# A change to a kernel

A Trainium2 kernel in Tile for eight cores. Each change is traced through the code before it is run; then its result is given, and at the end why.

## The inputs

From the reference program:

~~~python
D_MODEL = 1024
BATCH = 1
SEQ = 512
DEPTH = 2
D_MIX = D_MODEL
HEAD_DIM = 64
H_FOX = 6
FOX_W = H_FOX * HEAD_DIM
CONV_GROUPS = 4
CONV_W = CONV_GROUPS * HEAD_DIM
CONV_K = 3
H_MLA = 6
Q_LORA = 256
KV_LORA = 256
QK_NOPE = 64
QK_ROPE = 32
V_DIM = 64
MLA_W = H_MLA * V_DIM
N_OUT_HEADS = D_MIX // HEAD_DIM
IN_W = 3 * FOX_W + H_FOX + 3 * CONV_W + Q_LORA + KV_LORA + QK_ROPE
ROPE_THETA = 10000.0
Q_BLOCK = 128
D_FF = 2816
N_EXPERTS = 8
TOP_K = 2
D_EXPERT = 3584
MOE_BLOCK = 128
N_DENSE = (DEPTH + 1) // 2
N_MOE = DEPTH // 2
ALPHA = (2 * DEPTH) ** 0.25
BETA = (8 * DEPTH) ** -0.25
LN_EPS = 1e-5
RMS_EPS = 1e-6
kernel_name = 'hybrid_fox_conv_mla_deepnorm_moe'
_drawn_inputs = setup_float32
def setup_float32(seed: int = 0) -> dict:
    key = jax.random.key(0)
    ks = jax.random.split(key, 24)
    def nrm(k, shape, scale):
        return jax.random.normal(k, shape, jnp.float32) * scale
    return {
        'x': nrm(ks[0], (BATCH, SEQ, D_MODEL), 1.0),
        'c': nrm(ks[1], (BATCH, D_MODEL), 1.0),
        'w_mod': nrm(ks[2], (DEPTH, D_MODEL, 6 * D_MODEL), 0.3 * D_MODEL ** -0.5),
        'b_mod': nrm(ks[3], (DEPTH, 6 * D_MODEL), 0.02),
        'w_in': nrm(ks[4], (DEPTH, D_MODEL, IN_W), D_MODEL ** -0.5),
        'b_fgate': jnp.linspace(1.0, 5.0, H_FOX, dtype=jnp.float32)[None, :] + nrm(ks[5], (DEPTH, H_FOX), 0.1),
        'w_conv': nrm(ks[6], (DEPTH, CONV_K, CONV_W), CONV_K ** -0.5),
        'q_norm_g': 1.0 + nrm(ks[7], (DEPTH, Q_LORA), 0.02),
        'kv_norm_g': 1.0 + nrm(ks[8], (DEPTH, KV_LORA), 0.02),
        'w_uq': nrm(ks[9], (DEPTH, Q_LORA, H_MLA * (QK_NOPE + QK_ROPE)), Q_LORA ** -0.5),
        'w_ukv': nrm(ks[10], (DEPTH, KV_LORA, H_MLA * (QK_NOPE + V_DIM)), KV_LORA ** -0.5),
        'head_norm_g': 1.0 + nrm(ks[11], (DEPTH, D_MIX), 0.02),
        'w_o': nrm(ks[12], (DEPTH, D_MIX, D_MODEL), BETA * D_MIX ** -0.5),
        'ln1_g': 1.0 + nrm(ks[13], (DEPTH, D_MODEL), 0.02),
        'ln1_b': nrm(ks[14], (DEPTH, D_MODEL), 0.02),
        'ln2_g': 1.0 + nrm(ks[15], (DEPTH, D_MODEL), 0.02),
        'ln2_b': nrm(ks[16], (DEPTH, D_MODEL), 0.02),
        'ffn_w_gate': nrm(ks[17], (N_DENSE, D_MODEL, D_FF), D_MODEL ** -0.5),
        'ffn_w_up': nrm(ks[18], (N_DENSE, D_MODEL, D_FF), D_MODEL ** -0.5),
        'ffn_w_down': nrm(ks[19], (N_DENSE, D_FF, D_MODEL), BETA * D_FF ** -0.5),
        'router_w': nrm(ks[20], (N_MOE, D_MODEL, N_EXPERTS), D_MODEL ** -0.5),
        'exp_w_gate': nrm(ks[21], (N_MOE, N_EXPERTS, D_MODEL, D_EXPERT), D_MODEL ** -0.5),
        'exp_w_up': nrm(ks[22], (N_MOE, N_EXPERTS, D_MODEL, D_EXPERT), D_MODEL ** -0.5),
        'exp_w_down': nrm(ks[23], (N_MOE, N_EXPERTS, D_EXPERT, D_MODEL), BETA * D_EXPERT ** -0.5),
    }
def setup_float32(seed=0):
    import zlib
    import numpy as np
    out = dict(_drawn_inputs(seed))
    spreads = {}
    factors = {'q_norm_g': 8.0, 'kv_norm_g': 5.372, 'head_norm_g': 4.138}
    for name, (base, spread) in spreads.items():
        noise = np.random.default_rng([zlib.crc32(name.encode()), seed]).standard_normal(out[name].shape)
        drawn = base * np.exp(spread * noise) if base else spread * noise
        out[name] = jnp.asarray(drawn.astype(out[name].dtype))
    for name, factor in factors.items():
        out[name] = (out[name] * factor).astype(out[name].dtype)
    return out
def setup_inputs():
    return {k: jnp.asarray(v).astype(jnp.bfloat16) for k, v in setup_float32(0).items()}
~~~

## The kernel

This version passes the check below. Parts that the changes do not touch are left out, as marked.

~~~python
import numpy as np
from concourse import mybir
from concourse.dve_ops import TENSOR_MUL_SAT
import concourse.bass as bass
F32 = mybir.dt.float32
F16 = mybir.dt.float16
BF16 = mybir.dt.bfloat16
I32 = mybir.dt.int32
U32 = mybir.dt.uint32
ACT = mybir.ActivationFunctionType
ALU = mybir.AluOpType
AX = mybir.AxisListType
# ... lines 13 to 15 left out
def input_shard_spec():
    return {
        "x": (None, CORES, None),
        "w_mod": (None, None, CORES),
        "ffn_w_gate": (None, None, CORES),
        "ffn_w_up": (None, None, CORES),
        "ffn_w_down": (None, CORES, None),
        "exp_w_gate": (None, None, None, CORES),
        "exp_w_up": (None, None, None, CORES),
        "exp_w_down": (None, None, CORES, None),
# ... lines 26 to 34 stand in the diff
    base[64:128, 192:256] = 1.0 / 64
    for p in range(3):
        for a in range(2):
            for j in range(3):
                base[32 * j + 2 * p + a, 256 + p * 128 + a * 64:256 + p * 128 + (a + 1) * 64] = 1.0
    mask = np.zeros((8, 128, 512), np.float32)
    for r in range(8):
        q = r * 64 + np.arange(64)
        m = np.where(np.arange(512)[None, :] <= q[:, None], 0.0, -1e30)
        mask[r, 0:64] = m
        mask[r, 64:128] = m
    inv = 10000.0 ** (-np.arange(0, 32, 2, dtype=np.float32) / np.float32(32))
    ang = np.arange(512, dtype=np.float32)[None, :] * inv[:, None].astype(np.float32)
    cos, sin = np.cos(ang), np.sin(ang)
    rope = np.zeros((8, 32, 2, 64), np.float32)
    for r in range(8):
        s = slice(r * 64, r * 64 + 64)
        rope[r, 0:16, 0] = cos[:, s]
        rope[r, 16:32, 0] = cos[:, s]
        rope[r, 0:16, 1] = sin[:, s]
        rope[r, 16:32, 1] = sin[:, s]
    sio = np.zeros((8, 64, 128), np.float32) + 128 * np.arange(8)[:, None, None] + np.arange(128)
    return base, mask.astype(np.float32), rope.astype(np.float32), sio.astype(np.float32)
def kernel(tc, ins, outs):
    nc = tc.nc
    pid = nc.partition_id()
    base_np, mask_np, rope_np, sio_np = _tables()
    t_base = nc.inline_tensor(base_np, name="tbase")
    t_mask = nc.inline_tensor(mask_np, name="tmask")
    t_rope = nc.inline_tensor(rope_np, name="trope")
    t_sio = nc.inline_tensor(sio_np, name="tsio")
    from contextlib import ExitStack
    with ExitStack() as st:
# ... lines 68 to 73 stand in the diff
        sp = st1.enter_context(tc.sbuf_pool(name="small", bufs=1))
        sp2 = st1.enter_context(tc.sbuf_pool(name="small2", bufs=2))
        def big():
            return eb.tile([128, 11264], BF16, name="eb", tag="eb")
        def ps(shape, dt=F32):
            return pp.tile(shape, dt, tag="ps", name="ps")
        mm = nc.tensor.matmul
        SYNC = mybir.DependencyInfo(mybir.DependencyClass.Sync, mybir.DependencyReason.DATA)
        def load(out, in_, after=None):
            d = nc.sync.dma_start(out=out, in_=in_)
            if after is not None:
                tc.add_manual_dep(d.ins, after.ins.name, SYNC, reason="load window")
            return d
        def act_table(name):
            tc.keep_in_program_order(nc.scalar.preload_act_table_set(name))
        V = nc.vector
# ... lines 90 to 175 stand in the diff
        V.memset(onesb[:], 1.0 / 1024)
        ones256 = cp.tile([128, 128], BF16, name="ones256")
        V.memset(ones256[:], 1.0 / 256)
        eps_ln = cp.tile([128, 1], F32, name="eps_ln")
        V.memset(eps_ln[:], 1e-5)
        eps_rms = cp.tile([128, 1], F32, name="eps_rms")
        V.memset(eps_rms[:], 1e-6)
        bfg32 = cp.tile([6, 2], F32, name="bfg32")
        V.tensor_copy(bfg32[:], bfg[:])
        pA = ps([128, 104], BF16)
        nc.tensor.transpose(pA[:], vecA[:], idb[0:104, 0:104])
        vA = cp.tile([128, 104], F32, name="vA")
        V.tensor_copy(vA[:], pA[:])
        pB = ps([128, 100], BF16)
        nc.tensor.transpose(pB[:], vecB[:], idb[0:100, 0:100])
        vB = cp.tile([128, 100], F32, name="vB")
        V.tensor_copy(vB[:], pB[:])
        vG = cp.tile([128, 64], F32, name="vG")
        V.tensor_scalar(vG[:], vB[:, 0:64], ALPHA, None, op0=ALU.mult)
        def avec(n, l):
            return vG[:, VB[n] + l * 8:VB[n] + (l + 1) * 8]
        def vec(n, l, cnt):
            return vB[:, VB[n] + l * cnt:VB[n] + (l + 1) * cnt]
        pX = ps([128, 8, 64], BF16)
        for k in range(8):
            nc.tensor.transpose(pX[:, k, :], x_tok[:, k * 128:(k + 1) * 128], idb[0:64, 0:64])
# ... lines 202 to 204 left out
        nc.gpsimd.tensor_scalar(xA[:], xT[:], ALPHA, None, op0=ALU.mult)
        ce = cp.tile([128, 8], F32, name="ce")
        S.activation(ce[:], vA[:, 96:104], ACT.Exp, scale=-1.0)
        V.tensor_scalar(ce[:], ce[:], 1.0, None, op0=ALU.add)
        V.reciprocal(ce[:], ce[:])
        V.tensor_tensor(ce[:], ce[:], vA[:, 96:104], op=ALU.mult)
        chl = cp.tile([128, 8, 2], BF16, name="chl")
# ... lines 212 to 218 stand in the diff
                    mm(pM[:, j, :], lhsT=wm[l][:, k, j * 128:(j + 1) * 128], rhs=chl[:, k, :],
                       start=(k == 0), stop=(k == 7))
            mine = cp.tile([128, 6], F32, name=f"modmine{l}")
            V.tensor_reduce(mine[:], pM[:], axis=AX.X, op=ALU.add)
            every = cp.tile([128, 8, 6], F32, name=f"modall{l}")
            with tc.collective(replica_groups=GROUPS, shared_outs=[every[:]], sems=1) as cc:
                inc = cc.remote_dma_broadcast_einops(every[:], mine[:], remote_sem=cc.sems[0], repeat="R p f -> S p R f")
                cc.wait_inc(cc.sems[0], inc, acquire=[every[:]])
            mod = cp.tile([128, 48], F32, name=f"mod{l}")
            V.tensor_tensor(mod[:], every[:].rearrange("p r f -> p (r f)"), vA[:, l * 48:(l + 1) * 48], op=ALU.add)
# ... lines 229 to 234 stand in the diff
            return v.unsqueeze(2).to_broadcast([v.shape[0], v.shape[1], n])
        def combine(g, b, scale, shift, name):
            A = cp.tile([128, 8], F32, name=name + "A")
            B = cp.tile([128, 8], F32, name=name + "B")
            V.tensor_tensor(A[:], g, scale, op=ALU.mult)
            V.tensor_tensor(B[:], b, scale, op=ALU.mult)
            V.tensor_tensor(B[:], B[:], shift, op=ALU.add)
            return A[:], B[:]
        def affine(n, A, B):
            h32 = sp.tile([128, 8, 64], F32, name="h32", tag="G")
            hi = sp2.tile([128, 8, 64], F16, name="h_hi")
            for k in range(8):
                V.tensor_scalar(h32[:, k, :], n[:, k, :], A[:, k:k + 1], B[:, k:k + 1], op0=ALU.mult, op1=ALU.add)
                if k % 4 == 3:
                    S.copy(hi[:, k - 3:k + 1, :], h32[:, k - 3:k + 1, :])
            return h32, hi
        def layer_norm(ys, gate, ax):
            r = sp.tile([128, 8, 64], F32, name="ln_r", tag="Fc")
            r16 = sp.tile([128, 8, 64], F16, name="ln_r16")
            sq = sp.tile([128, 8, 64], BF16, name="ln_sq")
            for k in range(8):
                V.scalar_tensor_tensor(out=r[:, k, :], in0=ys(k), scalar=gate[:, k:k + 1], in1=ax[:, k, :],
                                       op0=ALU.mult, op1=ALU.add)
# ... lines 258 to 261 left out
            for i, src in enumerate((r16, sq)):
                for k in range(8):
                    mm(pm[:, i, :], lhsT=onesb[:], rhs=src[:, k, :], start=(k == 0), stop=(k == 7))
            st_ = sp.tile([128, 4, 64], F32, name="ln_st")
            V.tensor_copy(st_[:, 0, :], pm[:, 0, :])
            V.tensor_tensor(st_[:, 1, :], st_[:, 0, :], st_[:, 0, :], op=ALU.mult)
# ... lines 268 to 271 left out
            for h in range(2):
                V.tensor_tensor(r[:, 4 * h:4 * h + 4], r[:, 4 * h:4 * h + 4], bcm(st_[:, 2, :], 4), op=ALU.mult)
            return r
        def bcm(v, n=8):
            return v.unsqueeze(1).to_broadcast([128, n, 64])
        def residual(n, g, b, pool=None):
            x = (pool or sp2).tile([128, 8, 64], F32, name="xT")
# ... lines 279 to 294 stand in the diff
                nc.gpsimd.tensor_copy(wq[:, k, :, 112:128], uq[:, k, :, 64:80])
            def proj(out, c0, m, lo=False, wt=None):
                n = 16 if lo else 8
                i = 0
                for src in ((hhi, hlo) if lo else (hhi,)):
                    for k in range(8):
                        lw = win[:, k, c0:c0 + m] if wt is None else wt[:, k, c0:c0 + m]
                        mm(out, lhsT=lw, rhs=src[:, k, :], start=(i == 0), stop=(i == n - 1))
# ... lines 303 to 313 left out
            for g in range(2):
                for t in range(2):
                    mm(pS[:, g, :], lhsT=ones256[:], rhs=lsq[:, g * 2 + t, :], start=(t == 0), stop=(t == 1))
# ... lines 317 to 332 left out
            for t in range(4):
                gcol = vec("q_norm_g" if t < 2 else "kv_norm_g", l, 2)[:, t % 2:t % 2 + 1]
                V.scalar_tensor_tensor(out=lat[:, t, :], in0=lat[:, t, :], scalar=gcol, in1=lrs[:, t // 2, :],
                                       op0=ALU.mult, op1=ALU.mult)
# ... lines 337 to 341 left out
            V.tensor_tensor(u[:, :, 2:66], cg[:], pU[:, 4:6, :], op=ALU.mult)
# ... lines 343 to 349 left out
            V.scalar_tensor_tensor(out=fa[:], in0=fx[:], scalar=-1.0, in1=fx[:], op0=ALU.mult, op1=ALU.max)
# ... lines 351 to 353 left out
            lf = sp.tile([6, 64], F32, name="lf")
            V.tensor_tensor(lf[:], fx[:], fa[:], op=ALU.subtract)
            kf = sp.tile([128, 3, 64], F16, name="kf")
            S.copy(kf[:], pK[:])
# ... lines 358 to 364 stand in the diff
                    for k in range(2):
                        mm(pKM[:, h, :], lhsT=ukv[:, k, h, 0:64], rhs=src[:, 2 + k, :], start=(i == 0), stop=(i == 3))
                        i += 1
            pVM = ps([64, 6, 64])
            i = 0
            for src in (lhi, llo):
                for k in range(2):
                    mm(pVM[:], lhsT=src[:, 2 + k, :], rhs=ukv[:, k, :, 64:128], start=(i == 0), stop=(i == 3))
                    i += 1
            km = sp.tile([96, 6, 64], F16, name="km")
# ... lines 375 to 378 left out
            V.tensor_tensor(kr1[64:96], pR[64:96, :], rope[64:96, 0, :], op=ALU.mult)
            V.tensor_tensor(kr2[64:96], pR[96:128, :], rope[64:96, 1, :], op=ALU.mult)
            V.tensor_tensor(km[64:96], kr1[64:96].unsqueeze(1).to_broadcast([32, 6, 64]),
                            kr2[64:96].unsqueeze(1).to_broadcast([32, 6, 64]), op=ALU.add)
            kfa = ap.tile([128, 8, 3, 64], F16, name="kfa")
            kma = ap.tile([96, 8, 6, 64], F16, name="kma")
            vas = [ap.tile([128, 8, 384], F16, name=f"vsa{g}", tag=f"vsa{g}") for g in range(2)]
            lfa = ap.tile([6, 8, 64], F32, name="lfa", tag="xtok")
            hla = ap.tile([128, 8, 4], F32, name="hla")
            shared = [lfa[:], hla[:], kfa[:], vas[0][0:64], kma[:], vas[1][0:64]]
# ... lines 389 to 405 left out
            for h in range(6):
                i = 0
                for src in (lhi, llo):
                    for k in range(2):
                        mm(pQM[:, h, :], lhsT=wq[:, k, h, :], rhs=src[:, k, :], start=(i == 0), stop=(i == 3))
                        i += 1
            qm = sp.tile([96, 6, 64], F16, name="qm")
# ... lines 413 to 415 left out
            V.tensor_tensor(qr1[64:96], pQM[64:96], rope[64:96, 0, :].unsqueeze(1).to_broadcast([32, 6, 64]), op=ALU.mult)
            V.tensor_tensor(qr2[64:96], pQM[96:128], rope[64:96, 1, :].unsqueeze(1).to_broadcast([32, 6, 64]), op=ALU.mult)
# ... lines 418 to 420 left out
            if l == 0:
                V.memset(ones6[:], 1.0)
                mixer.ones6 = ones6
                fst = ap.tile([96, 512], BF16, name="fst")
                V.memset(fst[:], 0.0)
                mixer.fst = fst
            fst = mixer.fst
            V.tensor_tensor_scan(out=Fc[:], data0=mixer.ones6[:], data1=lfa[:].rearrange("p r f -> p (r f)"), initial=0.0,
                                 op0=ALU.mult, op1=ALU.add)
            G = sp.tile([6, 512], F32, name="G", tag="G")
            V.tensor_scalar(G[:], Fc[:], -8.0, None, op0=ALU.mult)
            V.tensor_copy(fst[0:6, :], G[:])
            V.tensor_tensor(G[:], G[:], fst[0:6, :], op=ALU.subtract)
            V.tensor_copy(fst[32:38, :], G[:])
# ... lines 435 to 446 stand in the diff
                    for a in range(2):
                        o_ = pS_[a * 64:(a + 1) * 64]
                        if grp == 0:
                            mm(o_, lhsT=qf[a * 64:(a + 1) * 64, p, :], rhs=kfa[a * 64:(a + 1) * 64, :, p, :],
                               start=True, stop=False, skip_group_check=True)
                        else:
                            mm(o_, lhsT=qm[:, 2 * p + a, :], rhs=kma[:, :, 2 * p + a, :], start=True, stop=True)
                    if grp == 0:
                        mm(pS_[:], lhsT=sel[:, p, :], rhs=fst[:], start=False, stop=True, skip_group_check=True)
                    sm = sp2.tile([128, 512], F32, name="sm", tag="sm")
                    mx = sp2.tile([128, 1], F32, name="mx")
                    V.tensor_tensor_reduce(out=sm[:], in0=pS_[:].rearrange("p r f -> p (r f)"), in1=mask[:], op0=ALU.add,
                                           op1=ALU.min, scale=-sc, scalar=3.0e38, accum_out=mx[:])
                    pr = sp2.tile([128, 512], F16, name="pr")
# ... lines 461 to 463 left out
                    dg = sp2.tile([128, 128], F16, name="dg")
                    V.tensor_scalar(dg[:], id16[:], den[:, 1:2], None, op0=ALU.mult)
                    pT = ps([128, 4, 128])
                    for b in range(4):
                        mm(pT[:, b, :], lhsT=pr[:, b * 128:(b + 1) * 128], rhs=dg[:], start=True, stop=True)
                    pt = sp2.tile([128, 4, 128], F16, name="pt")
# ... lines 470 to 479 left out
            V.tensor_copy(u[:, :, 0:2], hz[:, bass.ds(pid, 1), :].rearrange("p o (t j) -> p (o t) j", t=2))
            cw = vec("w_conv", l, 6)
            for t in range(2):
                cv = sp2.tile([128, 64], F32, name="cv")
                V.tensor_scalar(cv[:], u[:, t, 0:64], cw[:, t:t + 1], None, op0=ALU.mult)
                V.scalar_tensor_tensor(out=cv[:], in0=u[:, t, 1:65], scalar=cw[:, 2 + t:3 + t], in1=cv[:], op0=ALU.mult, op1=ALU.add)
                V.scalar_tensor_tensor(out=cv[:], in0=u[:, t, 2:66], scalar=cw[:, 4 + t:5 + t], in1=cv[:], op0=ALU.mult, op1=ALU.add)
                V.tensor_tensor(oT[:, 3 + t, :], cv[:], bg[:, t, :], op=ALU.mult)
# ... lines 488 to 490 left out
            mm(pN[:], lhsT=blk[:], rhs=osq[:], start=True, stop=True)
# ... lines 492 to 494 left out
            V.tensor_tensor(ors[:], ors[:], bc(vec("head_norm_g", l, 8)), op=ALU.mult)
            on = sp.tile([128, 8, 64], F16, name="on")
            V.tensor_tensor(on[:], oT[:], ors[:], op=ALU.mult)
            pYs = []
            for m in range(8):
# ... lines 500 to 506 stand in the diff
        ones16 = cp.tile([128, 64], F16, name="ones16")
        V.memset(ones16[:], 1.0)
        def exchange_h(hhi, extra=None):
            ha = ap.tile([128, 8, 8, 64], F16, name="ha", tag="ha")
            outs_ = [ha[:]]
            if extra is not None:
                outs_.append(extra[0][:])
            with tc.collective(replica_groups=GROUPS, shared_outs=outs_, sems=1) as cc:
                tot = cc.remote_dma_broadcast_einops(ha[:].rearrange("p r k f -> p r (k f)"), hhi[:].rearrange("p k f -> p (k f)"),
                                                     remote_sem=cc.sems[0], repeat="R p f -> S p R f")
                if extra is not None:
                    tot += cc.remote_dma_broadcast_einops(extra[0][:].rearrange("p r k f -> p r (k f)"),
                                                          extra[1][:].rearrange("p k f -> p (k f)"),
                                                          remote_sem=cc.sems[0], repeat="R p f -> S p R f")
                cc.wait_inc(cc.sems[0], tot, acquire=outs_)
            return ha
        def reduce_scatter(send):
            recv = ap.tile([128, 8, 512], F16, name="recv", tag="ha")
            with tc.collective(replica_groups=GROUPS, shared_outs=[recv[:]], sems=1) as cc:
                inc = cc.remote_dma_broadcast_einops(recv[:], send[:], remote_sem=cc.sems[0], rearrange="R p S f -> S p R f")
                cc.wait_inc(cc.sems[0], inc, acquire=[recv[:]])
            pYs = []
# ... lines 529 to 535 stand in the diff
            t = sp.tile([128, 3, 512], F16, name="t_ff")
            for j, width in enumerate((128, 128, 96)):
                pg = ps([128, 8, 64])
# ... lines 539 to 559 stand in the diff
        act_table("natural_log_exp_and_others")
        send = ap.tile([128, 8, 8, 64], F16, name="send", tag="vsa0")
        for m in range(8):
            pd = ps([128, 8, 64])
            for j, width in enumerate((128, 128, 96)):
# ... lines 565 to 576 stand in the diff
        pay = cp.tile([64, 4], F32, name="pay")
        htok = cp.tile([64, 1024], BF16, name="htok")
        pl = ps([64, 8])
        for k in range(8):
            mm(pl[:], lhsT=hhi[:, k, :], rhs=rtr[:, k, :], start=(k == 0), stop=(k == 7))
        pT = ps([64, 8, 128], F16)
        for k in range(8):
            nc.tensor.transpose(pT[:, k, :], hhi[:, k, :], id16[:])
# ... lines 585 to 587 left out
        V.max(out=m8[:], in_=lg[:])
        mi = sp.tile([64, 8], U32, name="mi")
        V.max_index(out=mi[:], in_max=m8[:], in_values=lg[:])
# ... lines 591 to 595 left out
        V.tensor_scalar(pay[:, 2:3], w1[:, 1:2], 1.0, None, op0=ALU.add)
        V.reciprocal(pay[:, 2:3], pay[:, 2:3])
        V.tensor_tensor(pay[:, 3:4], w1[:, 1:2], pay[:, 2:3], op=ALU.mult)
        st1.close()
# ... lines 600 to 606 stand in the diff
        with tc.collective(replica_groups=GROUPS, shared_outs=[pall[:], hall[:]], sems=2) as cc:
            i0 = cc.remote_dma_broadcast_einops(pall[:], pay[:], remote_sem=cc.sems[0], repeat="R p f -> S p R f")
            i1 = cc.remote_dma_broadcast_einops(hall[:], htok[:], remote_sem=cc.sems[1], repeat="R p f -> S p R f")
            cc.wait_inc(cc.sems[0], i0, acquire=[pall[:]])
            cc.wait_inc(cc.sems[1], i1, acquire=[hall[:]])
        mk = sp.tile([64, 2, 8, 8], F32, name="mk")
        for c in range(2):
            V.tensor_tensor(mk[:, c], iota8.unsqueeze(1).to_broadcast([64, 8, 8]),
                            pall[:, :, c:c + 1].to_broadcast([64, 8, 8]), op=ALU.is_equal)
# ... lines 616 to 618 left out
        mm(pP[:], lhsT=tri[:], rhs=mall[:], start=True, stop=False, skip_group_check=True)
        for R in range(7):
            mm(pP[:, R + 1:8, :], lhsT=one1[0:64, 0:64], rhs=mall[:, R, :].unsqueeze(1).to_broadcast([64, 7 - R, 8]),
               start=False, stop=(R == 6), skip_group_check=True)
        pC = ps([64, 8])
        for R in range(8):
            mm(pC[:], lhsT=one1[0:64, 0:64], rhs=mall[:, R, :], start=(R == 0), stop=(R == 7))
        tot = sp.tile([64, 3, 8], F32, name="tot")
        V.tensor_copy(tot[:, 0], pC[:])
        V.tensor_tensor_scan(out=tot[:, 1], data0=ones8[:], data1=tot[:, 0], initial=0.0, op0=ALU.mult, op1=ALU.add)
        V.tensor_tensor(tot[:, 1], tot[:, 1], tot[:, 0], op=ALU.subtract)
        V.tensor_scalar(tot[:, 2], tot[:, 0], 1.0, None, op0=ALU.max)
        cnt = sp.tile([1, 2, 8], I32, name="cnt")
        V.tensor_copy(cnt[:], tot[0:1, 1:3])
# ... lines 633 to 635 left out
        for c in range(2):
            V.tensor_tensor(mk[:, c], mk[:, c], pos[:], op=ALU.mult)
        V.tensor_reduce(sl[:], mk[:], axis=AX.X, op=ALU.add)
        oh1 = sp.tile([64, 8, 128], BF16, name="oh1", tag="Fc")
        oh = sp.tile([64, 8, 128], BF16, name="oh", tag="oh")
        for R in range(8):
            V.tensor_scalar(oh1[:, R, :], siota[:], sl[:, 0, R:R + 1], None, op0=ALU.is_equal)
            V.scalar_tensor_tensor(out=oh[:, R, :], in0=siota[:], scalar=sl[:, 1, R:R + 1], in1=oh1[:, R, :],
                                   op0=ALU.is_equal, op1=ALU.add)
        xb = sp.tile([128, 8, 128], BF16, name="xb", tag="xb")
        for half in range(2):
            px = ps([128, 4, 128])
# ... lines 648 to 655 stand in the diff
        nc.gpsimd.tensor_copy(wtk[:, :, 1], pall[:, :, 3])
        nc.gpsimd.tensor_tensor(wtk[:, :, 3], pall[:, :, 2], pall[:, :, 3], op=ALU.subtract)
        pI = ps([128, 2])
        for R in range(8):
            mm(pI[:], lhsT=oh[:, R, :], rhs=wtk[:, R, 0:2], start=(R == 0), stop=False)
        for R in range(8):
            mm(pI[:], lhsT=oh1[:, R, :], rhs=wtk[:, R, 2:4], start=False, stop=(R == 7))
        sinf = sp.tile([128, 2], F32, name="sinf")
        V.tensor_copy(sinf[:], pI[:])
        xs = mp.tile([128, 8, 1536], BF16, name="xs", tag="xs")
        sall = sp.tile([128, 8, 2], F32, name="sall")
        nc.gpsimd.memset(xs[:, :, 1024:1536], 0.0)
        with tc.collective(replica_groups=GROUPS, shared_outs=[xs[:], sall[:]], sems=1) as cc:
            inc = 0
            for k in range(8):
                inc += cc.remote_dma_broadcast_einops(xs[:, k, 0:1024].rearrange("p (R s) -> p R s", R=8), xb[:, k, :],
# ... lines 672 to 702 stand in the diff
                    pg, pu = ps([128, 512]), ps([128, 512])
                    for p_, c0 in ((pg, j * 128), (pu, 512 + j * 128)):
                        for k in range(8):
                            mm(p_[:].shape_from_register(n_p), lhsT=wgu[:, k, c0:c0 + 128],
                               rhs=xe[:, k, :].shape_from_register(n_p), start=(k == 0), stop=(k == 7))
                    g_, u_, w_ = pg[:], pu[:], 128
                else:
                    pg = ps([128, 512])
                    for k in range(8):
                        mm(pg[:].shape_from_register(n_p),
                           lhsT=wgu[:, k, 384:512],
                           rhs=xe[:, k, :].shape_from_register(n_p), start=(k == 0), stop=(k == 7))
                    g_, u_, w_ = pg[0:64], pg[64:128], 64
                sg = sp2.tile([128, 512], F16, name="sg")
# ... lines 717 to 719 left out
            for m in range(8):
                pd = ps([128, 512])
                for j in range(4):
                    mm(pd[:].shape_from_register(n_p), lhsT=wd[:, j, m * 128:(m + 1) * 128],
                       rhs=t[:, j, :].shape_from_register(n_p), start=(j == 0), stop=(j == 3))
                if m % 2:
# ... lines 726 to 732 stand in the diff
            inc = cc.remote_dma_broadcast_einops(yr[:], send[:, :, 0:1024], remote_sem=cc.sems[0], rearrange="R p S f -> S p R f")
            cc.wait_inc(cc.sems[0], inc, acquire=[yr[:]])
        ys = sp.tile([128, 8, 128], F16, name="ys", tag="xb")
        for half in range(2):
            pq = ps([128, 4, 128])
            for b in range(4):
                for r in range(8):
                    c0 = (half * 4 + b) * 128
                    mm(pq[:, b, :], lhsT=yr[:, r, c0:c0 + 128], rhs=id16[:], start=(r == 0), stop=(r == 7))
            (S.copy if half else V.tensor_copy)(ys[:, half * 4:half * 4 + 4, :], pq[:])
        po = ps([128, 512])
        for b in range(8):
            mm(po[:], lhsT=ys[:, b, :], rhs=wsc[:, b, :], start=(b == 0), stop=(b == 7))
        yo = sp.tile([128, 8, 64], F16, name="yo")
        V.tensor_copy(yo[:], po[:].rearrange("p (r f) -> p r f", r=8))
        yT = sp.tile([128, 8, 64], F16, name="yT")
        with tc.collective(replica_groups=GROUPS, shared_outs=[yT[:]], sems=1) as cc:
            inc = cc.remote_dma_broadcast_einops(yT[:], yo[:], remote_sem=cc.sems[0], rearrange="R p S f -> S p R f")
# ... lines 751 to 754 left out
        for k in range(8):
            V.tensor_scalar(xb[:, k, :], n[:, k, :], g_[:, k:k + 1], b_[:, k:k + 1], op0=ALU.mult, op1=ALU.add)
# ... lines 757 to 759 left out
        xs = sp.tile([64, 1024], BF16, name="xsend", tag="oh")
        V.tensor_copy(xs[:], pT[:].rearrange("p k f -> p (k f)"))
        xa = mp.tile([64, 8, 1024], BF16, name="xa", tag="xs")
        with tc.collective(replica_groups=GROUPS, shared_outs=[xa[:]], sems=1) as cc:
            inc = cc.remote_dma_broadcast_einops(xa[:], xs[:], remote_sem=cc.sems[0], repeat="R p f -> S p R f")
            cc.wait_inc(cc.sems[0], inc, acquire=[xa[:]])
        nc.sync.dma_start(out=outs[0][0].rearrange("(r p) d -> p r d", p=64), in_=xa[:])
~~~

## The check

Each version is built for the chip and then run in the instruction-level simulator with its race detector on. The run must end, and the outputs must be finite and agree with the reference within bounds. A version can fail by a data race, a semaphore race, a deadlock, NaN or inf, wrong values, a read of memory that it has not written, or a refusal by the build. The simulator fills memory that was never written with NaN and refuses most reads of bytes that still belong to an earlier tile. Tile gives a tile its slot at its first write; tiles of one tag take their slots in the order in which the code first writes them, while other ready work may be reordered; a deadlock over slots is found when the kernel is built. The race detector takes semaphore waits and drains, with what follows from them, as order. Queue order serves between TensorE's matmuls and transposes, except in the row-tile case below; on another engine it does not order a compute instruction's write after an earlier compute instruction's read, whatever the distance. It also counts as data races, when nothing orders them, two engines on one PSUM bank and 32-partition quadrant, reads included; two matmuls from different row tiles of one tiling mode into one bank and quadrant; and two Pool instructions in which different Q7 cores both read or both write the same 16 partitions, the cores being counted from each operand's start partition. A wait on an engine's compute instruction covers its earlier compute instructions. Most reads of SBUF or PSUM bytes last written under another tensor's name are refused, padding included.

## Change 1, to the kernel above

~~~diff
--- before.py
+++ after.py
@@ -26,9 +26,9 @@
     }
 def _tables():
     base = np.zeros((128, 1232), np.float32)
-    base[0:64, 640:704] = np.triu(np.ones((64, 64)), 1)
+    base[0:64, 512:576] = np.triu(np.ones((64, 64)), 1)
     base[:, 704:712] = np.arange(8)
-    base[0:64, 712:720] = np.arange(64)[:, None] + 64 * np.arange(8)[None, :]
+    base[0:64, 584:592] = np.arange(64)[:, None] + 64 * np.arange(8)[None, :]
     base[:, 720:1232] = np.arange(512)
     base[:, 0:128] = np.eye(128)
     base[0:64, 128:192] = 1.0 / 64
@@ -68,6 +68,8 @@
         cp = st.enter_context(tc.sbuf_pool(name="const", bufs=1))
         eb = st.enter_context(tc.sbuf_pool(name="eb", bufs=2))
         pp = st.enter_context(tc.psum_pool(name="ps", bufs=8))
+        wip = st.enter_context(tc.sbuf_pool(name="wip", bufs=1))
+        st.enter_context(tc.manual_schedule(engines={mybir.EngineType.SP}))
         st1 = ExitStack()
         wp = st1.enter_context(tc.sbuf_pool(name="wts", bufs=1))
         ap = st1.enter_context(tc.sbuf_pool(name="act", bufs=1))
@@ -90,86 +92,102 @@
         S = nc.scalar
         act_table("natural_log_exp_and_others")
         x_tok = ap.tile([64, 1024], BF16, name="x_tok", tag="xtok")
-        nc.sync.dma_start(out=x_tok[:], in_=ins["x"][0])
         vecA = cp.tile([104, 128], BF16, name="vecA")
-        nc.sync.dma_start(out=vecA[96:104, :], in_=ins["c"][0].rearrange("(k p) -> k p", p=128))
-        nc.sync.dma_start(out=vecA[0:96, :], in_=ins["b_mod"].rearrange("l (g p) -> (l g) p", p=128))
-        base = cp.tile([128, 1232], F32, name="base")
-        nc.sync.dma_start(out=base[:], in_=t_base[:, :])
-        wm = [big()[:, 0:6144].rearrange("p (k n) -> p k n", k=8)]
-        nc.sync.dma_start(out=wm[0], in_=ins["w_mod"][0].rearrange("(k p) n -> p k n", p=128))
+        load(vecA[96:104, :], ins["c"][0].rearrange("(k p) -> k p", p=128))
+        ident = cp.tile([128, 128], F32, name="ident")
+        load(ident[:], t_base[:, 0:128])
+        load(x_tok[:], ins["x"][0])
+        wm = []
+        def load_mod(l):
+            t = big()[:, 0:6144].rearrange("p (k n) -> p k n", k=8)
+            src = ins["w_mod"][l].rearrange("(k p) n -> p k n", p=128)
+            wm.append(t)
+            for k in range(0, 8, 4):
+                load(t[:, k:k + 4], src[:, k:k + 4])
+        load_mod(0)
+        load(vecA[0:96, :], ins["b_mod"].rearrange("l (g p) -> (l g) p", p=128))
         vecB = cp.tile([100, 128], BF16, name="vecB")
         o = 0
         VB = {}
+        small = []
         for n, cnt in (("ln1_g", 16), ("ln1_b", 16), ("ln2_g", 16), ("ln2_b", 16), ("head_norm_g", 16),
                        ("q_norm_g", 4), ("kv_norm_g", 4)):
-            nc.sync.dma_start(out=vecB[o:o + cnt, :], in_=ins[n].rearrange("l (k p) -> (l k) p", p=128))
+            small.append((vecB[o:o + cnt, :], ins[n].rearrange("l (k p) -> (l k) p", p=128)))
             VB[n] = o
             o += cnt
-        nc.sync.dma_start(out=vecB[o:o + 12, :], in_=ins["w_conv"].rearrange("l j (t p) -> (l j t) p", p=128))
+        small.append((vecB[o:o + 12, :], ins["w_conv"].rearrange("l j (t p) -> (l j t) p", p=128)))
         VB["w_conv"] = o
         bfg = cp.tile([6, 2], BF16, name="bfg")
-        nc.sync.dma_start(out=bfg[:], in_=ins["b_fgate"].rearrange("l h -> h l"))
+        small.append((bfg[:], ins["b_fgate"].rearrange("l h -> h l")))
+        rope = cp.tile([96, 2, 64], F32, name="rope")
+        small.append((rope[64:96], t_rope[bass.ds(pid, 1)].rearrange("o p a f -> (o p) a f")))
+        base = cp.tile([128, 592], F32, name="base")
+        small.append((base[:], t_base[:, 128:720]))
         mask = ap.tile([128, 512], F32, name="mask")
-        nc.sync.dma_start(out=mask[:], in_=t_mask[bass.ds(pid, 1), :, :].rearrange("o p f -> (o p) f"))
-        rope = cp.tile([96, 2, 64], F32, name="rope")
-        nc.sync.dma_start(out=rope[64:96], in_=t_rope[bass.ds(pid, 1)].rearrange("o p a f -> (o p) a f"))
-        siota = cp.tile([64, 128], F32, name="siota")
-        nc.sync.dma_start(out=siota[:], in_=t_sio[bass.ds(pid, 1)].rearrange("o p f -> (o p) f"))
-        rtr = cp.tile([128, 8, 8], BF16, name="rtr")
-        nc.sync.dma_start(out=rtr[:], in_=ins["router_w"][0].rearrange("(k p) e -> p k e", p=128))
-        def load_mixer_weights(l):
-            w = {}
-            w["in"] = wp.tile([128, 8, 2470], BF16, name="w_in", tag="w_in")
+        small.append((mask[:], t_mask[bass.ds(pid, 1), :, :].rearrange("o p f -> (o p) f")))
+        def load_in(l, after=None):
+            t = wip.tile([128, 19760], BF16, name="w_in", tag="w_in")[:].rearrange("p (k n) -> p k n", k=8)
             src = ins["w_in"][l].rearrange("(k p) n -> p k n", p=128)
             for k in range(8):
-                nc.sync.dma_start(out=w["in"][:, k, :], in_=src[:, k, :])
-            w["uq"] = wp.tile([128, 2, 576], BF16, name="w_uq")
-            nc.sync.dma_start(out=w["uq"][:], in_=ins["w_uq"][l].rearrange("(k p) n -> p k n", p=128))
-            w["ukv"] = wp.tile([128, 2, 768], BF16, name="w_ukv")
-            nc.sync.dma_start(out=w["ukv"][:], in_=ins["w_ukv"][l].rearrange("(k p) n -> p k n", p=128))
-            w["o"] = wp.tile([128, 8, 1024], BF16, name="w_o", tag="w_o")
-            nc.sync.dma_start(out=w["o"][:], in_=ins["w_o"][l].rearrange("(k p) n -> p k n", p=128))
-            return w
-        W0 = load_mixer_weights(0)
-        wm.append(big()[:, 0:6144].rearrange("p (k n) -> p k n", k=8))
-        nc.sync.dma_start(out=wm[1], in_=ins["w_mod"][1].rearrange("(k p) n -> p k n", p=128))
-        ffn = big()
-        wfg = ffn[:, 0:2816].rearrange("p (k n) -> p k n", k=8)
-        wfu = ffn[:, 2816:5632].rearrange("p (k n) -> p k n", k=8)
-        wfd = ffn[:, 5632:8704].rearrange("p (j n) -> p j n", j=3)
-        nc.sync.dma_start(out=wfg, in_=ins["ffn_w_gate"][0].rearrange("(k p) n -> p k n", p=128))
-        nc.sync.dma_start(out=wfu, in_=ins["ffn_w_up"][0].rearrange("(k p) n -> p k n", p=128))
-        nc.sync.dma_start(out=wfd[:, 0:2], in_=ins["ffn_w_down"][0][0:256].rearrange("(j p) n -> p j n", p=128))
-        nc.sync.dma_start(out=wfd[0:96, 2], in_=ins["ffn_w_down"][0][256:352])
-        def load_expert(e, t):
+                load(t[:, k, :], src[:, k, :], after if k == 0 else None)
+                if l == 0:
+                    for _ in range(2):
+                        if small:
+                            load(*small.pop(0))
+            return t
+        def load_up(l, after=None):
+            uq = wp.tile([128, 2, 576], BF16, name="w_uq")
+            load(uq[:], ins["w_uq"][l].rearrange("(k p) n -> p k n", p=128), after)
+            ukv = wp.tile([128, 2, 768], BF16, name="w_ukv")
+            load(ukv[:], ins["w_ukv"][l].rearrange("(k p) n -> p k n", p=128))
+            return uq, ukv
+        def load_o(l, after):
+            t = wp.tile([128, 8, 1024], BF16, name="w_o", tag="w_o")
+            src = ins["w_o"][l].rearrange("(k p) n -> p k n", p=128)
+            for k in range(0, 8, 2):
+                load(t[:, k:k + 2], src[:, k:k + 2], after if k == 0 else None)
+            return t
+        def load_ffn(after=None):
+            ffn = big()
+            wfg = ffn[:, 0:2816].rearrange("p (k n) -> p k n", k=8)
+            wfu = ffn[:, 2816:5632].rearrange("p (k n) -> p k n", k=8)
+            wfd = ffn[:, 5632:8704].rearrange("p (j n) -> p j n", j=3)
+            load(wfg, ins["ffn_w_gate"][0].rearrange("(k p) n -> p k n", p=128), after)
+            load(wfu, ins["ffn_w_up"][0].rearrange("(k p) n -> p k n", p=128))
+            load(wfd[:, 0:2], ins["ffn_w_down"][0][0:256].rearrange("(j p) n -> p j n", p=128))
+            load(wfd[0:96, 2], ins["ffn_w_down"][0][256:352])
+            return wfg, wfu, wfd
+        win0 = load_in(0)
+        while small:
+            load(*small.pop(0))
+        up0 = load_up(0)
+        def load_expert(e, t, after=None):
             wgu = t[:, 0:7168].rearrange("p (k n) -> p k n", k=8)
             wd = t[:, 7168:11264].rearrange("p (j n) -> p j n", j=4)
-            nc.sync.dma_start(out=wgu[:, :, 0:448], in_=ins["exp_w_gate"][0, e].rearrange("(k p) n -> p k n", p=128))
+            load(wgu[:, :, 0:448], ins["exp_w_gate"][0, e].rearrange("(k p) n -> p k n", p=128), after)
             up = ins["exp_w_up"][0, e].rearrange("(k p) n -> p k n", p=128)
-            nc.sync.dma_start(out=wgu[:, :, 512:896], in_=up[:, :, 0:384])
-            nc.sync.dma_start(out=wgu[:, :, 448:512], in_=up[:, :, 384:448])
-            nc.sync.dma_start(out=wd[:, 0:3], in_=ins["exp_w_down"][0, e, 0:384].rearrange("(j p) n -> p j n", p=128))
+            load(wgu[:, :, 512:896], up[:, :, 0:384])
+            load(wgu[:, :, 448:512], up[:, :, 384:448])
+            load(wd[:, 0:3], ins["exp_w_down"][0, e, 0:384].rearrange("(j p) n -> p j n", p=128))
             nc.gpsimd.memset(wd[64:128, 3], 0.0)
-            nc.sync.dma_start(out=wd[0:64, 3], in_=ins["exp_w_down"][0, e, 384:448])
+            load(wd[0:64, 3], ins["exp_w_down"][0, e, 384:448])
             return wgu, wd
         id16 = cp.tile([128, 128], F16, name="id16")
-        V.tensor_copy(id16[:], base[:, 0:128])
+        V.tensor_copy(id16[:], ident[:])
         idb = cp.tile([128, 128], BF16, name="idb")
-        V.tensor_copy(idb[:], base[:, 0:128])
+        V.tensor_copy(idb[:], ident[:])
         blk = cp.tile([128, 128], BF16, name="blk")
-        V.tensor_copy(blk[:], base[:, 128:256])
+        V.tensor_copy(blk[:], base[:, 0:128])
         sel = cp.tile([96, 3, 128], BF16, name="sel")
-        V.tensor_copy(sel[:], base[0:96, 256:640].rearrange("p (a b) -> p a b", a=3))
+        V.tensor_copy(sel[:], base[0:96, 128:512].rearrange("p (a b) -> p a b", a=3))
         tri = cp.tile([64, 64], BF16, name="tri")
-        V.tensor_copy(tri[:], base[0:64, 640:704])
+        V.tensor_copy(tri[:], base[0:64, 512:576])
         one1 = cp.tile([64, 64], BF16, name="one1")
         V.memset(one1[:], 1.0)
         ones8 = cp.tile([64, 8], F32, name="ones8")
         V.memset(ones8[:], 1.0)
-        iota8 = base[0:64, 704:712]
-        tokid = base[0:64, 712:720]
-        tiota = base[:, 720:1232]
+        iota8 = base[0:64, 576:584]
+        tokid = base[0:64, 584:592]
         ones32 = cp.tile([128, 128], F32, name="ones32")
         V.memset(ones32[:], 1.0 / 1024)
         onesb = cp.tile([128, 128], BF16, name="onesb")
@@ -212,7 +230,7 @@
         V.tensor_copy(chl[:, :, 0], ce[:])
         V.tensor_tensor(chl[:, :, 1], ce[:], chl[:, :, 0], op=ALU.subtract)
         mods = []
-        for l in range(2):
+        def modulation(l):
             pM = ps([128, 6, 2])
             for j in range(6):
                 for k in range(8):
@@ -229,6 +247,7 @@
             for c in (1, 2, 4, 5):
                 V.tensor_scalar(mod[:, c * 8:(c + 1) * 8], mod[:, c * 8:(c + 1) * 8], 1.0, None, op0=ALU.add)
             mods.append(mod)
+        modulation(0)
         def chunk(l, c):
             return mods[l][:, c * 8:(c + 1) * 8]
         def bc(v, n=64):
@@ -279,16 +298,16 @@
             nc.gpsimd.tensor_tensor(x[:], n[:], bc(g), op=ALU.mult)
             nc.gpsimd.tensor_tensor(x[:], x[:], bc(b), op=ALU.add)
             return x
-        def mixer(l, w, h32, hhi):
+        def mixer(l, win, up, h32, hhi, after_exchange):
             hlo = sp.tile([128, 8, 64], F16, name="h_lo")
             V.tensor_tensor(hlo[:], h32[:], hhi[:], op=ALU.subtract)
-            win = w["in"]
+            w_uq, w_ukv = up
             wkr = wp.tile([128, 8, 64], BF16, name="wkr")
             nc.gpsimd.tensor_copy(wkr[:, :, 0:32], win[:, :, 2438:2470])
             nc.gpsimd.tensor_scalar(wkr[:, :, 32:48], win[:, :, 2454:2470], -1.0, None, op0=ALU.mult)
             nc.gpsimd.tensor_copy(wkr[:, :, 48:64], win[:, :, 2438:2454])
             wq = wp.tile([128, 2, 6, 128], BF16, name="wq")
-            uq = w["uq"][:].rearrange("p k (h d) -> p k h d", h=6)
+            uq = w_uq[:].rearrange("p k (h d) -> p k h d", h=6)
             for k in range(2):
                 nc.gpsimd.tensor_copy(wq[:, k, :, 0:96], uq[:, k])
                 nc.gpsimd.tensor_scalar(wq[:, k, :, 96:112], uq[:, k, :, 80:96], -1.0, None, op0=ALU.mult)
@@ -358,7 +377,7 @@
             vs = sp.tile([64, 2, 384], F16, name="vs")
             S.copy(vs[:, 0], pV[:])
             pKM = ps([64, 6, 64])
-            ukv = w["ukv"][:].rearrange("p k (h d) -> p k h d", h=6)
+            ukv = w_ukv[:].rearrange("p k (h d) -> p k h d", h=6)
             for h in range(6):
                 i = 0
                 for src in (lhi, llo):
@@ -435,12 +454,14 @@
             gm = sp.tile([6, 512], BF16, name="gm")
             V.tensor_copy(gm[:], G[:])
             V.tensor_tensor(fst[64:70, :], G[:], gm[:], op=ALU.subtract)
+            for va in vas:
+                vv = va[:].rearrange("p (b two) f -> p b two f", two=2)
+                arrived = V.tensor_copy(vv[64:128, :, 0, :], vv[0:64, :, 1, :])
+            w_o = after_exchange(arrived)
             oT = sp.tile([128, 8, 64], F32, name="oT")
             for grp in range(2):
                 sc = 0.125 if grp == 0 else 96.0 ** -0.5
                 va = vas[grp]
-                vv = va[:].rearrange("p (b two) f -> p b two f", two=2)
-                V.tensor_copy(vv[64:128, :, 0, :], vv[0:64, :, 1, :])
                 pO = ps([128, 3, 64])
                 for p in range(3):
                     pS_ = ps([128, 8, 64])
@@ -500,7 +521,7 @@
                 if m % 2 == 0:
                     pYs.append(ps([128, 2, 64]))
                 for t in range(8):
-                    mm(pYs[-1][:, m % 2, :], lhsT=w["o"][:, t, m * 128:(m + 1) * 128], rhs=on[:, t, :], start=(t == 0), stop=(t == 7))
+                    mm(pYs[-1][:, m % 2, :], lhsT=w_o[:, t, m * 128:(m + 1) * 128], rhs=on[:, t, :], start=(t == 0), stop=(t == 7))
             return lambda k: pYs[k // 2][:, k % 2, :]
         hz = cp.tile([128, 9, 4], F32, name="hz")
         V.memset(hz[:], 0.0)
@@ -529,7 +550,7 @@
             for h in range(2):
                 pY = ps([128, 4, 64])
                 for r in range(8):
-                    mm(pY[:], lhsT=id16[:], rhs=recv[:, r, h * 256:(h + 1) * 256], start=(r == 0), stop=(r == 7))
+                    X["rs_mm"] = mm(pY[:], lhsT=id16[:], rhs=recv[:, r, h * 256:(h + 1) * 256], start=(r == 0), stop=(r == 7))
                 pYs.append(pY)
             return lambda k: pYs[k // 4][:, k % 4, :]
         def ffn_hidden(wg, wu, ha):
@@ -539,21 +560,29 @@
                 pu = ps([128, 8, 64])
                 c0 = j * 128
                 for k in range(8):
-                    mm(pg[0:width], lhsT=wg[:, k, c0:c0 + width], rhs=ha[:, :, k, :], start=(k == 0), stop=(k == 7))
+                    X["ffn_mm"] = mm(pg[0:width], lhsT=wg[:, k, c0:c0 + width], rhs=ha[:, :, k, :], start=(k == 0), stop=(k == 7))
                 for k in range(8):
                     mm(pu[0:width], lhsT=wu[:, k, c0:c0 + width], rhs=ha[:, :, k, :], start=(k == 0), stop=(k == 7))
+                if j == 0:
+                    X["win1"] = load_in(1, X["ffn_mm"])
                 sg = sp2.tile([128, 512], F32, name="sg", tag="sm")
                 S.activation(sg[0:width], pg[0:width].rearrange("p r f -> p (r f)"), ACT.Silu)
                 V.tensor_tensor(t[0:width, j, :], sg[0:width], pu[0:width].rearrange("p r f -> p (r f)"), op=ALU.mult)
             return t
         h32, hhi = affine(xT, chunk(0, 1), chunk(0, 0))
         A, B = combine(vec("ln1_g", 0, 8), vec("ln1_b", 0, 8), chunk(0, 4), chunk(0, 3), "c0")
-        pY = mixer(0, W0, h32, hhi)
+        X = {}
+        def window0(inst):
+            w_o = load_o(0, inst)
+            X["ffn"] = load_ffn()
+            load_mod(1)
+            return w_o
+        pY = mixer(0, win0, up0, h32, hhi, window0)
+        modulation(1)
         n = layer_norm(pY, chunk(0, 2), xA)
         h32, hhi = affine(n, A, B)
         xA = residual(n, avec("ln1_g", 0), avec("ln1_b", 0))
-        W1 = load_mixer_weights(1)
-        EW = [load_expert(e, big()) for e in range(2)]
+        wfg, wfu, wfd = X["ffn"]
         act_table("silu_and_others")
         ha = exchange_h(hhi)
         t = ffn_hidden(wfg, wfu, ha)
@@ -565,12 +594,26 @@
                 mm(pd[:], lhsT=wfd[0:width, j, m * 128:(m + 1) * 128], rhs=t[0:width, j, :], start=(j == 0), stop=(j == 2))
             (V.tensor_copy if m % 2 else S.copy)(send[:, :, m, :], pd[:])
         pY = reduce_scatter(send[:].rearrange("p s m f -> p s (m f)"))
+        up1 = load_up(1, X["rs_mm"])
+        EW = [load_expert(0, big())]
         n = layer_norm(pY, chunk(0, 5), xA)
         A, B = combine(vec("ln2_g", 0, 8), vec("ln2_b", 0, 8), chunk(1, 1), chunk(1, 0), "c1")
         h32, hhi = affine(n, A, B)
         xA = residual(n, avec("ln2_g", 0), avec("ln2_b", 0))
         A, B = combine(vec("ln1_g", 1, 8), vec("ln1_b", 1, 8), chunk(1, 4), chunk(1, 3), "c2")
-        pY = mixer(1, W1, h32, hhi)
+        def window1(inst):
+            w_o = load_o(1, inst)
+            load(siota[:], t_sio[bass.ds(pid, 1)].rearrange("o p f -> (o p) f"))
+            load(rtr[:], ins["router_w"][0].rearrange("(k p) e -> p k e", p=128))
+            load(tiota[:], t_base[:, 720:1232])
+            EW.append(load_expert(1, big()))
+            X["w2"] = wip.tile([128, 19760], BF16, name="w_in", tag="w_in")
+            EW.append(load_expert(2, X["w2"][:, 0:11264]))
+            return w_o
+        siota = cp.tile([64, 128], F32, name="siota")
+        rtr = cp.tile([128, 8, 8], BF16, name="rtr")
+        tiota = cp.tile([128, 512], F32, name="tiota")
+        pY = mixer(1, X["win1"], up1, h32, hhi, window1)
         n = layer_norm(pY, chunk(1, 2), xA)
         h32, hhi = affine(n, A, B)
         xA = residual(n, avec("ln1_g", 1), avec("ln1_b", 1), cp)
@@ -600,7 +643,6 @@
         mp = st.enter_context(tc.sbuf_pool(name="moe", bufs=1))
         sp = st.enter_context(tc.sbuf_pool(name="small3", bufs=1))
         sp2 = st.enter_context(tc.sbuf_pool(name="small4", bufs=2))
-        EW += [load_expert(e, mp.tile([128, 11264], BF16, name=f"eb{e}", tag=f"eb{e}")) for e in (2, 3)]
         pall = sp.tile([64, 8, 4], F32, name="pall")
         hall = mp.tile([64, 8, 1024], BF16, name="hall", tag="send")
         act_table("silu_and_others")
@@ -648,8 +690,9 @@
             for kk in range(4):
                 k = half * 4 + kk
                 for R in range(8):
-                    mm(px[:, kk, :], lhsT=hall[:, R, k * 128:(k + 1) * 128], rhs=oh[:, R, :], start=(R == 0), stop=(R == 7))
+                    X["hall"] = mm(px[:, kk, :], lhsT=hall[:, R, k * 128:(k + 1) * 128], rhs=oh[:, R, :], start=(R == 0), stop=(R == 7))
             (S.copy if half else V.tensor_copy)(xb[:, half * 4:half * 4 + 4, :], px[:])
+        t3 = mp.tile([128, 11264], BF16, name="eb3", tag="eb3")
         wtk = sp.tile([64, 8, 4], F16, name="wtk")
         nc.gpsimd.memset(wtk[:], 0.0)
         nc.gpsimd.tensor_copy(wtk[:, :, 0], tokid)
@@ -672,31 +715,41 @@
                                                       remote_sem=cc.sems[0], repeat="R p s -> S p R s")
             inc += cc.remote_dma_broadcast_einops(sall[:], sinf[:], remote_sem=cc.sems[0], repeat="R p s -> S p R s")
             cc.wait_inc(cc.sems[0], inc, acquire=[xs[:], sall[:]])
-        wsc = mp.tile([128, 8, 512], F16, name="wsc")
+        wsc = X["w2"][:, 11264:15360].bitcast(F16).rearrange("p (b n) -> p b n", b=8)
         for b in range(8):
-            nc.gpsimd.tensor_scalar(wsc[:, b, :], tiota, sall[:, b, 0:1], sall[:, b, 1:2], op0=ALU.is_equal, op1=ALU.mult)
+            nc.gpsimd.tensor_scalar(wsc[:, b, :], tiota[:], sall[:, b, 0:1], sall[:, b, 1:2], op0=ALU.is_equal, op1=ALU.mult)
         def width(eng, e, i):
             r = eng.value_load(cnt[0:1, 1, e:e + 1], min_val=1, max_val=512)
             h = eng.shape_register(i)
             eng.move_shape([h], [[(1, r)]])
             return h
-        ye = mp.tile([128, 8, 512], F16, name="ye")
-        nc.gpsimd.memset(ye[:], 0.0)
+        ye = X["w2"][:, 15360:19456].bitcast(F16).rearrange("p (b n) -> p b n", b=8)
+        nc.gpsimd.memset(ye, 0.0)
         tex = [mp.tile([128, 4, 512], BF16, name=f"t_ex{i}") for i in range(2)]
         for i in range(2):
             nc.gpsimd.memset(tex[i][64:128, 3, :], 0.0)
         npe = [width(nc.tensor, e, e) for e in range(8)]
         send = mp.tile([128, 8, 1536], F16, name="send", tag="send")
         for e in range(8):
-            if e >= 4:
-                EW.append(load_expert(e, big() if e < 6 else mp.tile([128, 11264], BF16, name=f"eb{e}", tag=f"eb{e - 4}")))
+            if e >= 3:
+                if e == 3:
+                    t = t3
+                elif e == 99:
+                    t = X["w2"][:, 0:11264]
+                elif e == 7:
+                    t = mp.tile([128, 11264], BF16, name="eb7", tag="eb3")
+                elif e > 3:
+                    t = big()
+                EW.append(load_expert(e, t, X["xs_cp"] if e == 3 else None))
             wgu, wd = EW[e]
             n_p = npe[e]
             n_a = width(nc.scalar, e, e % 2)
             n_v = width(nc.vector, e, e % 2)
             base_v = nc.vector.value_load(cnt[0:1, 0, e:e + 1], min_val=0, max_val=1024)
             xe = sp2.tile([128, 8, 512], BF16, name="xe")
-            V.tensor_copy(xe[:], xs[:, :, bass.ds(base_v, 512)])
+            cp_ = V.tensor_copy(xe[:], xs[:, :, bass.ds(base_v, 512)])
+            if e == 0:
+                X["xs_cp"] = cp_
             t = tex[e % 2]
             for j in range(4):
                 if j < 3:
@@ -726,7 +779,7 @@
                     S.activation(ye[:, m, :].shape_from_register(n_a), pd[:].shape_from_register(n_a), ACT.Copy)
                 else:
                     V.tensor_copy(ye[:, m, :].shape_from_register(n_v), pd[:].shape_from_register(n_v))
-            V.tensor_copy(send[:, :, bass.ds(base_v, 512)], ye[:])
+            V.tensor_copy(send[:, :, bass.ds(base_v, 512)], ye)
         act_table("natural_log_exp_and_others")
         yr = mp.tile([128, 8, 1024], F16, name="yr", tag="xs")
         with tc.collective(replica_groups=GROUPS, shared_outs=[yr[:]], sems=1) as cc:
~~~

### Trace

1. Hunks in order.
 - `_tables`: the `triu` block moves from columns 640:704 to 512:576, and the token ids from 712:720 to 584:592. Columns 704:712, 720:1232 and the `sel` pattern lines stay.
 - Pools: a `wip` pool (bufs=1) below `st1`, and `manual_schedule` for SP.
 - Loads: `ident` takes `t_base[:, 0:128]`, `base` shrinks to 592 columns from `t_base[:, 128:720]`, and loads become helpers issued in windows. `siota`, `rtr` and `tiota` load later.
 - Table views: `blk`, `sel`, `tri`, `iota8` and `tokid` get indices 128 lower.
 - `modulation(l)` becomes a function; layer 1 runs after mixer 0.
 - `mixer` takes `win, up, after_exchange`; the two `vv` copies move ahead of the group loop.
 - `X` records instructions; `load_in(1)`, `load_up(1)` and expert loads are placed by them.
 - MoE: `wsc` and `ye` become views of `X["w2"]`; experts 3 to 7 load in the loop.

2. Table columns. Does each view of `base` find its data? The tile holds `t_base[:, 128:720]`, so tile column c is table column c + 128.
 - `blk`: tile 0:128 is table 128:256, where 1/64 is written. Good.
 - `sel`: tile 128:512 is table 256:640. The pattern writes `256 + p * 128 + a * 64`, with p = 0 at 256:384, p = 1 at 384:512 and p = 2 at 512:640. The range is right.
 - `tri`: tile 512:576 is table 640:704. The changed line writes `base[0:64, 512:576]`, table columns, and nothing now writes table 640:704. The base is `np.zeros`, so `tri` is all zeros.
 - `iota8`: tile 576:584 is table 704:712, `np.arange(8)`. Good.
 - `tokid`: tile 584:592 is table 712:720. The ids now go to table 584:592, so `tokid` is all zeros.

 The `_tables` writes took tile-relative indices while the array keeps table indices.

3. What do the misplaced blocks land on? Table 512:576 and 584:592 are both inside 512:640, the p = 2 block of `sel`. The pattern lines run afterwards and only set their own rows to 1.0, so other entries keep the stray numbers. In `sel[:, 2, :]`, rows 0 to 63 of columns 0:64 hold the triangle, and columns 72:80 hold `i + 64 R`, apart from rows 4, 5, 36 and 37 where the pattern overwrites its own half.

4. Does it reach a result? For grp 0, p = 2, `mm(pS_[:], lhsT=sel[:, p, :], rhs=fst[:], ...)` contracts the 96 rows. Rows 0 to 5 of `fst` are -8 times the cumulative forget sums of all six heads, and 32:38 and 64:70 hold the residuals. For column 10 of `sel[:, 2, :]`, intended weights are row 4 (and 36, 68) only; now rows 0 to 3 and 5 also weigh 1.0. Column 72 with R = 0 weighs row 1 by 1, and column 79 with R = 7 weighs row 0 by 448. The logits of heads 4 and 5 get other heads' decay, differing per key, so the softmax does not cancel it. The wrong attention goes into `oT` in both layers.

5. Is that finite? The weights are at most 511 and the `fst` sums are finite, so the fp32 logits stay far below overflow. The mask adds -1e30 and the row maximum is taken by `tensor_tensor_reduce`, so the exponentials should be bounded and the maximum entry contributes one to the sum, though lines 461 to 463 are left out. No infinity is visible.

6. The router side. `mm(pP[:], lhsT=tri[:], rhs=mall[:], start=True, ...)` now adds zero, so two tokens of one core sent to one expert receive the same slot. `xb` then sums their rows in a single column and other slots are zero. `nc.gpsimd.tensor_copy(wtk[:, :, 0], tokid)` writes zeros, so `sinf[:, 0]` is 0 for every slot and `wsc` puts every weight at token 0; tokens 1 to 511 get no expert output. The counts come from `one1`, not `tri`, so `cnt` stays within its limits (1 to 512, offsets to 1024) and `xs[:, :, bass.ds(base_v, 512)]` ends at 1536 at most. No access goes outside and no loop changes.

7. Does something fail sooner, such as a slot cycle on SP? `eb` has two slots. First writes: mod 0, ffn, mod 1, expert 0, expert 1, then experts 4, 5, 6. Mod 1 waits for `modulation(0)`, whose matmuls need only earlier loads. Expert 0 follows `modulation(1)` and the ffn; expert 1 takes the slot left. Expert 4 waits for expert 0's matmuls, expert 6 for expert 4's; every awaited reader depends on loads ahead in the SP order. `eb3` serves expert 3 and then 7 likewise.

8. `w_in` with one slot: layer 0, layer 1, then `X["w2"]`. `load_in(1, X["ffn_mm"])` comes after mixer 0. `X["w2"]` is first written in `window1`, after the printed readers of `win`; whether the omitted lines read it later is not shown. `after` for `load_o` is `arrived`, a VectorE copy needing no later load. No cycle is found.

9. New views: `X["w2"][:, 11264:15360]` is 4096 BF16, 8 × 512 F16, and `15360:19456` likewise, inside 19760. Both are written under the same tile before being read: `wsc` by `tensor_scalar`, `ye` by `memset(ye, 0.0)`. `wd` of expert 2 ends at 11264, so nothing overlaps. GpSimd writes SBUF here, which the Trainium skill's PSUM page does not restrict.

10. Space per partition. Constants: 512 + 2368 + 2048 = 4928 bytes against 4928. MoE phase: eb2 and eb3 plus `wsc` and `ye` were 61440; now `eb3` plus the `w_in` slot is 62048. Growth is 608 bytes, small.

11. Remaining places. The list `small` has 12 loads and `load_in(0)` pops up to 16, so all are issued. `EW` has 0, 1, 2 before the loop; e = 3 appends index 3 with `X["xs_cp"]` set at e = 0; e = 7 appends index 7. `vv` copies have one input each and run on both `vas` before use. `ident` is loaded before `id16` and `idb` read it.

12. Weighing. The certain fault is the `_tables` hunk: `tri` and `tokid` read as zeros and `sel[:, 2]` carries stray numbers. Every byte is written and every value found is finite, so nothing would stop the run; the loads and slots close on the printed lines. The forecast is that the run ends and its output disagrees with the reference, first through heads 4 and 5 of layer 0 and then throughout the MoE.

Verdict before the run: it gives wrong values (chance of passing: 2 in 100).

### Result

The version produced NaN or inf.

~~~text
concourse.bass_interp.WorkerFailure: Worker process crashed during simulation: 3 (exit code 1)
Worker 3 raised bass_rust.NonfiniteError: yo_3688 has 35 nonfinite elements, 0.42724609375%
~~~

## Trying a fix

Step 2 found it: `tokid` is zero, so step 6's weights all meet in column 0. On worker 3 that sum likely passes F16's 65504 in `yo_3688`; 35 elements are 0.427% of one 128 × 64 slice. `_tables` needs table columns 640:704 and 712:720.

~~~diff
--- before.py
+++ after.py
@@ -27,7 +27,7 @@
 def _tables():
     base = np.zeros((128, 1232), np.float32)
-    base[0:64, 512:576] = np.triu(np.ones((64, 64)), 1)
+    base[0:64, 640:704] = np.triu(np.ones((64, 64)), 1)
     base[:, 704:712] = np.arange(8)
-    base[0:64, 584:592] = np.arange(64)[:, None] + 64 * np.arange(8)[None, :]
+    base[0:64, 712:720] = np.arange(64)[:, None] + 64 * np.arange(8)[None, :]
     base[:, 720:1232] = np.arange(512)
     base[:, 0:128] = np.eye(128)
~~~

With both blocks at table columns, `tri` and `tokid` read their data through `t_base[:, 128:720]`, and `sel` loses the stray numbers, so slots are distinct and each weight meets its own token. No tile, load or count changes. The run already reached the sends of `yo`, so the slots and loads were built. What remains is a race or a late value error that the NaN check hid, such as in the `X["w2"]` views; that is unlikely. Chance of passing: 90 in 100.

The patched version passed the check.

The run confirms that the two restored column ranges suffice; the patched version was not run on a chip. Neither hunk was run alone, so the share of `tri`, of `tokid` and of the stray numbers in `sel` is not shown, and the F16 overflow stays an inference. The patch cures the fault, adds no order and gives up nothing: the shortened `base` and the load windows remain. No other printed table write needs mending.

## Why change 1 failed

The rule comes from the code: a view of `base` at tile column c reads table column c + 128, and `_tables` must write there. Before the change `base` held all 1232 columns from column 0, so tile and table indices were the same and one number served both.

A chip would be harmed whether or not the cast to F16 overflows: tokens 1 to 511 get no expert output.

The trace in hindsight. Step 12 went wrong: "Every byte is written and every value found is finite, so nothing would stop the run". Only step 5 tested finiteness, and only for the attention. Step 6 followed the two zeroed tables but closed on counts and bounds, and never followed the magnitudes to `yo = sp.tile([128, 8, 64], F16, name="yo")`.

With `tri` zero, every token of one core for one expert lands in one slot. Multiplying that through the gate and up product, the summed weights and the one column that collects all slots would have raised the overflow question before the run. The estimate is not tight: with even routing the sum may stay far below 65504, so an overflow may need concentrated routing, which the printed code alone does not settle.

Recounted, the index arithmetic of steps 2 to 4 and the sizes in steps 9 and 10 hold. The slot order of step 7 and the load counts of step 11 agree with the run of the patched version, which left them as they were.

To carry over. When a table's columns are renumbered for a sliced load, check each write against the source's own indices; and where the fault piles many terms into one element, follow the magnitude to every later F16 tile before forecasting wrong values.
